# A change to a kernel

A Trainium2 kernel in Tile for eight cores. Each change is traced through the code before it is run; then its result is given, and at the end why.

## The inputs

From the reference program:

~~~python
D_MODEL = 1024
BATCH = 1
SEQ = 1024
DEPTH = 2
DIFF_HEADS = 4
DIFF_QK_DIM = 32
DIFF_V_DIM = 2 * DIFF_QK_DIM
ATTN_BLOCK = 128
DIL_HEADS = 6
DIL_HEAD_DIM = 64
DIL_PATTERNS = ((128, 1), (512, 4), (2048, 16))
DIL_BLOCK = 128
SSD_HEADS = 6
SSD_HEAD_DIM = 64
SSD_GROUPS = 2
SSD_HEADS_PER_GROUP = SSD_HEADS // SSD_GROUPS
SSD_STATE = 128
SSD_CONV = 4
SSD_CHUNK = 128
SSD_INNER = SSD_HEADS * SSD_HEAD_DIM
SSD_XBC = SSD_INNER + 2 * SSD_GROUPS * SSD_STATE
DIFF_WIDTH = DIFF_HEADS * DIFF_V_DIM
DIL_WIDTH = DIL_HEADS * DIL_HEAD_DIM
MIX_WIDTH = DIFF_WIDTH + DIL_WIDTH + SSD_INNER
IN_SIZES = (DIFF_HEADS * 2 * DIFF_QK_DIM, DIFF_HEADS * 2 * DIFF_QK_DIM, DIFF_WIDTH,
            DIL_WIDTH, DIL_WIDTH, DIL_WIDTH,
            SSD_INNER, SSD_XBC, SSD_HEADS)
IN_WIDTH = sum(IN_SIZES)
IN_OFFSETS = tuple(sum(IN_SIZES[:i + 1]) for i in range(len(IN_SIZES) - 1))
D_FF = 2816
FFN_CONV = 3
ROPE_THETA = 10000.0
NORM_EPS = 1e-6
~~~

The reference program's inputs, by name, type and shape, before any split over the cores:

~~~text
x: bfloat16 [1, 1024, 1024]
pre_mix_norm: bfloat16 [2, 1024]
w_in: bfloat16 [2, 1024, 3206]
diff_lambda: bfloat16 [2, 4, 32]
diff_head_norm: bfloat16 [2, 64]
ssd_conv_w: bfloat16 [2, 4, 896]
ssd_conv_b: bfloat16 [2, 896]
ssd_dt_bias: bfloat16 [2, 6]
ssd_A_log: bfloat16 [2, 6]
ssd_D: bfloat16 [2, 6]
ssd_norm: bfloat16 [2, 384]
w_out: bfloat16 [2, 1024, 1024]
post_mix_norm: bfloat16 [2, 1024]
pre_ffn_norm: bfloat16 [2, 1024]
ffn_up: bfloat16 [2, 1024, 5632]
ffn_conv_w: bfloat16 [2, 3, 5632]
ffn_conv_b: bfloat16 [2, 5632]
ffn_down: bfloat16 [2, 2816, 1024]
post_ffn_norm: bfloat16 [2, 1024]
~~~

## The kernel

This version passes the check below.

~~~python
import math
from contextlib import ExitStack
import numpy as np
import ml_dtypes
import concourse.bass as bass
from concourse import mybir
BF = mybir.dt.bfloat16
HF = mybir.dt.float16
F32 = mybir.dt.float32
A = mybir.AluOpType
F = mybir.ActivationFunctionType
X = mybir.AxisListType.X
PSUM = bass.MemoryType.PSUM
GROUPS = [list(range(8))]
D = 1024
S = 1024
DFF = 2816
FC = 352
FT = (128, 128, 96)
NEG = -1.0e30
EPS = 1e-6
bf16 = ml_dtypes.bfloat16
DBG = None
def input_shard_spec():
    return {"x": (None, ("core_a", "core_b", "hbm"), None)}
def _tables():
    r = np.arange(128)
    pos = np.arange(S, dtype=np.float64)
    tabs = np.zeros((2, 128, 2, S))
    qsc = np.zeros((2, 128, 1))
    perm = np.zeros((2, 128, 128))
    for t in range(2):
        half = 16 if t == 0 else 32
        inv = np.exp(-math.log(10000.0) * np.arange(half) / half)
        d = r % (2 * half)
        ang = pos[None, :] * inv[d % half][:, None]
        c, s = np.cos(ang), np.sin(ang)
        s = np.where((d < half)[:, None], -s, s)
        scale = (2 * half) ** -0.5
        valid = np.ones(128) if t else ((r < 32) | (r >= 96)).astype(np.float64)
        qsc[t, :, 0] = scale * valid
        tabs[t, :, 0] = c
        tabs[t, :, 1] = s
        perm[t, r ^ half, r] = 1.0
    def mult(dist, t):
        if t == 0:
            return (dist >= 0).astype(np.int64)
        c = ((dist <= 128).astype(np.int64) + ((dist % 4 == 0) & (dist <= 512)) + ((dist % 16 == 0) & (dist <= 2048)))
        return np.where(dist >= 0, c, 0)
    j = np.arange(S)
    maskq = np.zeros((2, 128, S))
    for t in range(2):
        cq = mult(7 * 128 + r[:, None] - j[None, :], t)
        maskq[t] = np.where(cq > 0, np.log(np.maximum(cq, 1)), NEG)
    eye = np.eye(128)
    sq = np.stack([(r[:, None] <= r[None, :]).astype(np.float64), eye], axis=1)
    fsq = np.stack([(r[:, None] <= r[None, :]), (r[:, None] > r[None, :]), np.ones((128, 128))], axis=1)
    sel = np.zeros((8, 80))
    for c in range(8):
        for a in range(8):
            for b in range(8):
                sel[c, a * 8 + b] = float(a < b < c)
            sel[c, 64 + a] = float(a < c)
            sel[c, 72 + a] = float(a == c - 1)
    return dict(
        tabs=tabs.astype(np.float16), perm=perm.astype(np.float16), maskq=maskq.astype(np.float32), qsc=qsc.astype(np.float32),
        sq=sq.astype(bf16), eye=eye.astype(np.float16), fsq=fsq.astype(np.float32), sel=sel.astype(np.float32),
    )
def kernel(tc, ins, outs):
    nc = tc.nc
    T = {k: nc.inline_tensor(v, name=f"const_{k}") for k, v in _tables().items()}
    pid = nc.sync.partition_id()
    typ = nc.sync.snap(pid // 4)
    SYNC = mybir.DependencyInfo(mybir.DependencyClass.Sync, mybir.DependencyReason.DATA)
    NOSYNC = mybir.DependencyInfo(mybir.DependencyClass.NoSync, mybir.DependencyReason.DATA)
    def dbg(name, ap):
        if DBG is not None:
            DBG(tc, name, ap)
    def after(inst, *prev, info=SYNC):
        for p_ in prev:
            tc.add_manual_dep(inst.ins, p_.ins.name, info, reason="order")
    class Tables:
        cur = None
        load = None
        used = []
    def table(name):
        i = nc.scalar.preload_act_table_set(name)
        after(i, *Tables.used, info=NOSYNC)
        if Tables.load is not None:
            after(i, Tables.load, info=NOSYNC)
        Tables.load, Tables.used = i, []
    def act(out, in_, func, **kw):
        i = nc.scalar.activation(out, in_, func, **kw)
        if func in (F.Exp, F.Ln, F.Silu):
            after(i, Tables.load, info=NOSYNC)
            Tables.used.append(i)
        return i
    EXPSET, SILUSET = "natural_log_exp_and_others", "silu_and_others"
    with ExitStack() as es:
        cp = es.enter_context(tc.tile_pool(name="cp", bufs=1))
        wp = es.enter_context(tc.tile_pool(name="wp", bufs=1))
        hpool = es.enter_context(tc.tile_pool(name="hp", bufs=1))
        sp = es.enter_context(tc.tile_pool(name="sp", bufs=2))
        psum = {}
        nphase = [0]
        def phase(nb):
            if "st" in psum:
                psum["st"].close()
            st = psum["st"] = ExitStack()
            i_ = nphase[0]
            nphase[0] += 1
            psum["b"] = st.enter_context(tc.tile_pool(name=f"pb{i_}", bufs=nb, space=PSUM, reuse_waits="tile"))
            psum["s"] = st.enter_context(tc.tile_pool(name=f"ps{i_}", bufs=8 - 2 * nb, space=PSUM, reuse_waits="tile"))
        phase(2)
        def warm(n, width=128):
            pw = small([128, width])
            for _ in range(n):
                nc.tensor.matmul(pw[:], lhsT=ident, rhs=ident[:, 0:width], start=True, stop=True)
        def big(shape=(128, 1024), dt=F32):
            return psum["b"].tile(list(shape), dt, tag="big", name="big")
        def small(shape, dt=F32):
            return psum["s"].tile(list(shape), dt, tag="sm", name="sm")
        def lnexp(ss, n, cols, tag):
            ln = sp.tile([128, cols], F32, name=f"ln_{tag}")
            act(ln[:], ss, F.Ln, bias=eps[:], scale=1.0 / n)
            rs = sp.tile([128, cols], F32, name=f"rs_{tag}")
            act(rs[:], ln[:], F.Exp, scale=-0.5)
            return rs
        xin = cp.tile([128, D], BF, name="xin")
        nc.sync.dma_start(out=xin[:], in_=ins["x"][0])
        grow = cp.tile([128, 128], BF, name="grow")
        nc.vector.memset(grow[:], 0.0)
        table(EXPSET)
        eye = cp.tile([128, 128], HF, name="eye")
        nc.scalar.dma_start(out=eye[:], in_=T["eye"][:])
        ident = eye[:]
        sq = cp.tile([128, 2, 128], BF, name="sq")
        nc.scalar.dma_start(out=sq[:], in_=T["sq"][:])
        causT, identb = (sq[:, i, :] for i in range(2))
        crow = cp.tile([128, 128], BF, name="crow")
        nc.vector.memset(crow[:], 0.0)
        nc.sync.dma_start(out=grow[0:16, :], in_=ins["pre_mix_norm"][:, :].rearrange("l (a b) -> (l a) b", b=128))
        nc.sync.dma_start(out=grow[16:32, :], in_=ins["pre_ffn_norm"][:, :].rearrange("l (a b) -> (l a) b", b=128))
        nc.sync.dma_start(out=crow[0:56, :], in_=ins["ssd_conv_w"].rearrange("l c (a b) -> (l c a) b", b=128))
        eps = cp.tile([128, 1], F32, name="eps")
        nc.vector.memset(eps[:], EPS)
        one = cp.tile([128, 1], F32, name="one")
        nc.vector.memset(one[:], 1.0)
        gpt = small([128, 32], BF)
        nc.tensor.transpose(gpt[:], grow[0:32, :], identb[0:32, 0:32])
        gT = cp.tile([128, 32], F32, name="gT")
        nc.vector.tensor_copy(gT[:], gpt[:])
        W = [dict(), dict()]
        def load_qkv(l, which, *gate):
            if "qkv" not in W[l]:
                W[l]["qkv"] = wp.tile([128, 8, 3, 2, 64], BF, name="wqkv")
            w = W[l]["qkv"]
            src = ins["w_in"][l]
            for i, (d0, e0, e1) in enumerate(((0, 256, 64), (256, 384, 64), (512, 512, 64))):
                if i not in which:
                    continue
                offa = nc.sync.snap(pid * 64 + d0 + typ * (e0 + pid * e1))
                offb = nc.sync.snap(offa + typ * 64)
                for q, o in enumerate((offa, offb)):
                    after(nc.sync.dma_start(out=w[:, :, i, q, :], in_=src[:, bass.ds(o, 64)].rearrange("(k p) c -> p k c", p=128)), *gate)
        def load_ssd(l, *gate):
            w = wp.tile([128, 8, 1286], BF, name="wssd")
            for c0, c1 in ((384, 1286), (0, 384)):
                after(nc.sync.dma_start(out=w[:, :, c0:c1], in_=ins["w_in"][l][:, 1920 + c0:1920 + c1].rearrange("(k p) c -> p k c", p=128)), *gate)
            W[l]["ssd"] = w
        def load_out(l, *gate):
            w = wp.tile([128, 8, 1024], BF, name="wout")
            for h in range(2):
                after(nc.sync.dma_start(out=w[:, 4 * h:4 * h + 4, :], in_=ins["w_out"][l, 512 * h:512 * h + 512].rearrange("(k p) c -> p k c", p=128)), *gate)
            W[l]["out"] = w
        def load_up(l, *gate):
            w = wp.tile([128, 8, 2, FC], BF, name="wup")
            for gv in range(2):
                o = nc.sync.snap(pid * FC + gv * DFF)
                after(nc.sync.dma_start(out=w[:, :, gv, :], in_=ins["ffn_up"][l][:, bass.ds(o, FC)].rearrange("(k p) c -> p k c", p=128)), *gate)
            W[l]["up"] = w
        def load_down(l, fp, *gate):
            w = fp.tile([128, 8, 3, 1024], BF, name="wdown")
            for j in range(3):
                n = FT[j]
                after(nc.sync.dma_start(out=w[:n, :, j, :], in_=ins["ffn_down"][l].rearrange("(r c) d -> c r d", r=8)[j * 128:j * 128 + n]), *gate)
            W[l]["down"] = w
        load_qkv(0, (0, 1))
        x = cp.tile([128, D], F32, name="x")
        xb = cp.tile([128, D], BF, name="xin")
        def sumsq(src_halves, tag):
            ss = sp.tile([128, 2], F32, name=f"ss_{tag}")
            for h, s_ in enumerate(src_halves):
                jk = sp.tile([128, 512], BF, name="junk")
                nc.scalar.activation(jk[:], s_, F.Square, accum_out=ss[:, h:h + 1])
            tot = sp.tile([128, 1], F32, name=f"sst_{tag}")
            nc.vector.tensor_add(tot[:], ss[:, 0:1], ss[:, 1:2])
            return tot
        last_h = [None]
        def make_h(ss, goff, xsrc):
            rs = lnexp(ss[:], D, 1, "h")
            xn = sp.tile([128, D], HF, name="xnorm", bufs=1)
            hts = []
            tiles = [hpool.tile([128, 8, 2, 128], HF, name=f"HT{i}") for i in range(4)]
            with tc.collective(replica_groups=GROUPS, shared_outs=[t[:] for t in tiles], sems=4) as cc:
                incs = []
                for h in range(2):
                    c = slice(512 * h, 512 * h + 512)
                    nc.vector.tensor_scalar(xn[:, c], xsrc[:, c], rs[:], None, op0=A.mult)
                    pt = small([128, 4, 128], HF)
                    for k in range(4):
                        nc.tensor.transpose(pt[:, k, :], xn[:, (4 * h + k) * 128:(4 * h + k + 1) * 128], ident)
                    ht = hpool.tile([128, 4, 128], HF, name=f"hT{h}")
                    last_h[0] = nc.vector.tensor_mul(ht[:], pt[:], gT[:, goff + 4 * h:goff + 4 * h + 4].unsqueeze(2).broadcast_to([128, 4, 128]))
                    hts.append(ht)
                    for i in (2 * h, 2 * h + 1):
                        incs.append(cc.remote_dma_broadcast_einops(
                            tiles[i][:].rearrange("p r k t -> p r (k t)"),
                            ht[:, 2 * (i % 2):2 * (i % 2) + 2, :].rearrange("p k t -> p (k t)"),
                            remote_sem=cc.sems[i], repeat="R p f -> S p R f"))
                for i in range(4):
                    cc.wait_inc(cc.sems[i], incs[i], acquire=[tiles[i][:]])
                trig = cc.last_trigger
            return hts, tiles, trig
        def allgather(pool, src, n, name, dt=BF):
            t = pool.tile([128, 8, n], dt, name=name)
            with tc.collective(replica_groups=GROUPS, shared_outs=[t[:]], sems=1) as cc:
                inc = cc.remote_dma_broadcast_einops(t[:], src, remote_sem=cc.sems[0], repeat="R p f -> S p R f")
                cc.wait_inc(cc.sems[0], inc, acquire=[t[:]])
                trig = cc.last_trigger
            return t, trig
        def post_norm(pm, gain, last=False):
            ss = sp.tile([128, 2], F32, name="ss_a")
            mg = hpool.tile([128, D], F32, name="mg")
            tot = sp.tile([128, 1], F32, name="sst_a")
            for h in range(2):
                jk = sp.tile([128, 512], BF, name="junk")
                nc.scalar.activation(jk[:], pm[h][:], F.Square, accum_out=ss[:, h:h + 1])
            nc.vector.tensor_mul(mg[:, 0:512], pm[0][:], gain[:, 0:512])
            nc.vector.tensor_add(tot[:], ss[:, 0:1], ss[:, 1:2])
            nc.vector.tensor_mul(mg[:, 512:1024], pm[1][:], gain[:, 512:1024])
            rs = lnexp(tot[:], D, 1, "p")
            ss = sp.tile([128, 2], F32, name="ss_b")
            for h in range(2):
                c = slice(512 * h, 512 * h + 512)
                dst = xb if last else x
                nc.vector.scalar_tensor_tensor(dst[:, c], mg[:, c], rs[:], x[:, c], op0=A.mult, op1=A.add)
                if not last:
                    jk = sp.tile([128, 512], BF, name="junk")
                    nc.scalar.activation(jk[:], x[:, c], F.Square, accum_out=ss[:, h:h + 1])
            if last:
                return None
            tot = sp.tile([128, 1], F32, name="sst_b")
            nc.vector.tensor_add(tot[:], ss[:, 0:1], ss[:, 1:2])
            return tot
        ss = sumsq([xin[:, 0:512], xin[:, 512:1024]], "b")
        H0 = make_h(ss, 0, xin)
        nc.vector.tensor_copy(x[:], xin[:])
        h0 = last_h[0]
        gate0 = [h0]
        def load(dst, src, *gate):
            after(nc.sync.dma_start(out=dst, in_=src), *(gate or gate0))
        qsc = cp.tile([128, 1], F32, name="qsc")
        load(qsc[:], T["qsc"][bass.ds(typ, 1)].rearrange("o p b -> (o p) b"))
        perm = cp.tile([128, 128], HF, name="perm")
        load(perm[:], T["perm"][bass.ds(typ, 1)].rearrange("o p b -> (o p) b"))
        load_qkv(0, (2,), h0)
        tabs = cp.tile([128, 2, S], HF, name="tabs")
        load(tabs[:], T["tabs"][bass.ds(typ, 1)].rearrange("o p a b -> (o p) a b"))
        maskq = cp.tile([128, S], F32, name="maskq")
        load(maskq[:], T["maskq"][bass.ds(typ, 1)].rearrange("o p b -> (o p) b"))
        load_ssd(0, h0)
        brow = cp.tile([1, 2, 896], BF, name="brow")
        load(brow[:], ins["ssd_conv_b"][:, :].unsqueeze(0))
        sel = cp.tile([128, 80], F32, name="sel")
        load(sel[:], T["sel"][bass.ds(pid, 1)].rearrange("o b -> (o b)").partition_broadcast(128))
        fsq = cp.tile([128, 3, 128], F32, name="fsq")
        load(fsq[:], T["fsq"][:])
        ones65 = cp.tile([128, 128], HF, name="ones65")
        nc.vector.memset(ones65[:], 1.0)
        cpt = small([128, 56], BF)
        nc.tensor.transpose(cpt[:], crow[0:56, :], identb[0:56, 0:56])
        cT = cp.tile([128, 56], F32, name="cT")
        nc.vector.tensor_copy(cT[:], cpt[:])
        def bcast(name, ap, n, dt=BF):
            t = cp.tile([128, n], dt, name=name)
            load(t[:], ap.partition_broadcast(128))
            return t
        P = [dict(), dict()]
        def load_params(l):
            p = P[l]
            p["dtb"] = bcast(f"dtb{l}", ins["ssd_dt_bias"][l], 6)
            p["al"] = bcast(f"alog{l}", ins["ssd_A_log"][l], 6)
            p["D"] = bcast(f"ssdD{l}", ins["ssd_D"][l], 6)
            p["ssdn"] = bcast(f"ssdn{l}", ins["ssd_norm"][l], 384)
            p["dh"] = bcast(f"dhn{l}", ins["diff_head_norm"][l], 64)
            p["lm"] = bcast(f"lam{l}", ins["diff_lambda"][l].rearrange("a b -> (a b)"), 128)
        def load_norms(l):
            p = P[l]
            p["pmn"] = bcast(f"pmn{l}", ins["post_mix_norm"][l], D)
            p["pfn"] = bcast(f"pfn{l}", ins["post_ffn_norm"][l], D)
            fr = p["fr"] = cp.tile([4, 2, FC], BF, name=f"frow{l}")
            for gv in range(2):
                o = nc.sync.snap(pid * FC + gv * DFF)
                load(fr[0:3, gv, :], ins["ffn_conv_w"][l][:, bass.ds(o, FC)])
                load(fr[3:4, gv, :], ins["ffn_conv_b"][l:l + 1, bass.ds(o, FC)])
        def derive_mix(l):
            p = P[l]
            li = 0.8 - 0.6 * math.exp(-0.3 * l)
            lp = cp.tile([128, 2, 32], F32, name=f"lp{l}")
            lv = p["lm"][:].rearrange("p (a b c) -> p a b c", a=2, b=2)
            nc.vector.tensor_mul(lp[:], lv[:, :, 0, :], lv[:, :, 1, :])
            ls = cp.tile([128, 2], F32, name=f"ls{l}")
            nc.vector.reduce_sum(ls[:], lp[:], axis=X)
            p["dhn"] = cp.tile([128, 64], F32, name=f"dhg{l}")
            nc.vector.tensor_scalar_mul(p["dhn"][:], p["dh"][:], 1.0 - li)
            ea = cp.tile([128, 6], F32, name=f"ea{l}")
            le = cp.tile([128, 2], F32, name=f"le{l}")
            p["A"] = cp.tile([128, 6], F32, name=f"A{l}")
            p["nlam"] = cp.tile([128, 1], F32, name=f"nlam{l}")
            def exps():
                act(ea[:], p["al"][:], F.Exp)
                act(le[:], ls[:], F.Exp)
            def fin_A():
                nc.vector.tensor_scalar_mul(p["A"][:], ea[:], -1.0)
            def fin_lam():
                nc.vector.scalar_tensor_tensor(p["nlam"][:], le[:, 0:1], -1.0, le[:, 1:2], op0=A.mult, op1=A.add)
                nc.vector.tensor_scalar_add(p["nlam"][:], p["nlam"][:], -li)
            return exps, fin_A, fin_lam
        def derive_ffn(l):
            p = P[l]
            fr = p["fr"]
            pt = small([128, 6, 4], BF)
            t = cp.tile([128, 6, 4], F32, name=f"fT{l}")
            for gv in range(2):
                for j in range(3):
                    n = FT[j]
                    nc.tensor.transpose(pt[:n, 3 * gv + j, :], fr[:, gv, 128 * j:128 * j + n], identb[0:4, 0:4])
            nc.vector.tensor_copy(t[:, 0:6:3, :], pt[:, 0:6:3, :])
            nc.vector.tensor_copy(t[:, 1:6:3, :], pt[:, 1:6:3, :])
            nc.vector.tensor_copy(t[:96, 2:6:3, :], pt[:96, 2:6:3, :])
            p["fT"] = t
        diags = [None, None]
        def make_diags(l, *gate):
            dg = cp.tile([128, 4, 7, 128], HF, name="cdiag")
            for m in range(7):
                w4 = cT[:, 28 * l + m:28 * l + 28:7]
                i_ = nc.gpsimd.tensor_mul(dg[:, :, m, :], ident.unsqueeze(1).broadcast_to([128, 4, 128]), w4.unsqueeze(2).broadcast_to([128, 4, 128]))
                after(i_, *gate)
            diags[l] = dg
        make_diags(0)
        load_params(0)
        for l in range(2):
            p, w = P[l], W[l]
            if l == 0:
                hts, HT, trig_h = H0
            else:
                hts, HT, trig_h = make_h(ss, 8, x)
                warm(5)
            if l == 1:
                table(SILUSET)
            mxs = ExitStack()
            mp = mxs.enter_context(tc.tile_pool(name=f"mx{l}", bufs=1, reuse_waits="tile"))
            order = tc.manual_schedule(engines={mybir.EngineType.PE, mybir.EngineType.Activation, mybir.EngineType.DVE})
            order.__enter__()
            wq, wssd = w["qkv"], w["ssd"]
            raw = [mp.tile([128, S], HF, name=f"PT{i}", bufs=2)[:] for i in range(2)]
            qk = [mp.tile([128, S], HF, name=f"qk{i}") for i in range(2)]
            QT, KT = qk
            pqk = []
            mneg = mp.tile([128, 8, 2], F32, name="mneg")
            den = mp.tile([128, 8, 2], F32, name="den")
            osrc = mp.tile([128, 8, 128], HF, name="osrc")
            V = mp.tile([128, 8, 128], HF, name="V")
            def proj_qk(c, mid=None):
                pq = big((128, 2, 512))
                for k in range(8):
                    if k == 4 and mid is not None:
                        mid()
                    for i in range(2):
                        nc.tensor.matmul(pq[:, i, :], lhsT=wq[:, k, i].rearrange("p a b -> p (a b)"), rhs=HT[k // 2][:, 4 * c:4 * c + 4, k % 2, :], start=(k == 0), stop=(k == 7), skip_group_check=True)
                pqk.append(pq)
                cs = slice(512 * c, 512 * c + 512)
                nc.scalar.activation(raw[0][:, cs], pq[:, 0, :], F.Copy, scale=qsc[:])
                nc.scalar.activation(raw[1][:, cs], pq[:, 1, :], F.Copy)
            def rope(c):
                cs = slice(512 * c, 512 * c + 512)
                for i in range(2):
                    pw = small([128, 512])
                    nc.tensor.matmul(pw[:], lhsT=perm[:], rhs=raw[i][:, cs], start=True, stop=True)
                    t1 = mp.tile([128, 512], HF, name="ropet1", bufs=2)
                    nc.vector.tensor_mul(t1[:], raw[i][:, cs], tabs[:, 0, cs])
                    t2 = mp.tile([128, 512], HF, name="ropet2", bufs=2)
                    nc.vector.tensor_mul(t2[:], pw[:], tabs[:, 1, cs])
                    nc.vector.tensor_add(qk[i][:, cs], t1[:], t2[:])
            def proj_v(t0, t1, pv=None, c0=None):
                if pv is None:
                    pv, c0 = small([128, 4, 128]), t0
                for t in range(t0, t1):
                    for k in range(8):
                        nc.tensor.matmul(pv[:, t - c0, :], lhsT=HT[k // 2][:, t, k % 2, :], rhs=wq[:, k, 2].rearrange("p a b -> p (a b)"), start=(k == 0), stop=(k == 7))
                return pv, c0
            def evac_v(pv, c0):
                nc.scalar.activation(V[:, c0:c0 + 4, :], pv[:], F.Copy)
            Pq, PTs, Sc = {}, {}, {}
            def score_mm(qb):
                n = (qb + 1) * 128
                if n <= 512:
                    b = big((128, 2, 512))
                    pss = [b[:, 0, :], b[:, 1, :]]
                else:
                    pss = [big()[:, :], big()[:, :]]
                for k0 in range(0, n, 512):
                    kn = min(512, n - k0)
                    for a in range(2):
                        nc.tensor.matmul(pss[a][:, k0:k0 + kn], lhsT=QT[64 * a:64 * a + 64, qb * 128:qb * 128 + 128], rhs=KT[64 * a:64 * a + 64, k0:k0 + kn], start=True, stop=True)
                sc = mp.tile([128, 2, S if qb > 1 else 128 * (qb + 1)], F32, name="sc" if qb > 1 else f"sc{qb}", bufs=2 if qb > 1 else 1)
                Sc[qb] = (sc, pss)
            def score_max(qb, a):
                n = (qb + 1) * 128
                sc, pss = Sc[qb]
                nc.vector.tensor_tensor_reduce(out=sc[:, a, :n], in0=pss[a][:, :n], in1=maskq[:, (7 - qb) * 128:], scale=-1.0, scalar=-NEG, op0=A.add, op1=A.min, accum_out=mneg[:, qb, a:a + 1])
            def score(qb):
                score_mm(qb)
                score_max(qb, 0)
                score_max(qb, 1)
            def expo(qb, a=None):
                n = (qb + 1) * 128
                if a in (0, None):
                    Pq[qb] = mp.tile([128, 2, S], HF, name="pq", bufs=3)
                sc, pq = Sc[qb][0], Pq[qb]
                for a_ in ((0, 1) if a is None else (a,)):
                    act(pq[:, a_, :n], sc[:, a_, :n], F.Exp, scale=-1.0, bias=mneg[:, qb, a_:a_ + 1], accum_out=den[:, qb, a_:a_ + 1])
            def trans(qb):
                pq = Pq.pop(qb)
                nb = qb + 1
                PTs[qb] = []
                if qb < 4:
                    pt = small([128, 2, nb, 128], HF)
                    PT = mp.tile([128, 2, nb, 128], HF, name="PT1", bufs=2)
                    for a in range(2):
                        for kb in range(nb):
                            nc.tensor.transpose(pt[:, a, kb, :], pq[:, a, kb * 128:kb * 128 + 128], ident)
                        PTs[qb].append(PT[:, a])
                    nc.scalar.activation(PT[:], pt[:], F.Copy)
                    return
                for a in range(2):
                    pt = small([128, nb, 128], HF)
                    PT = mp.tile([128, nb, 128], HF, name=f"PT{a}", bufs=2)
                    for kb in range(nb):
                        nc.tensor.transpose(pt[:, kb, :], pq[:, a, kb * 128:kb * 128 + 128], ident)
                    if a == 0:
                        nc.scalar.activation(PT[:], pt[:], F.Copy)
                    else:
                        nc.vector.tensor_copy(PT[:], pt[:])
                    PTs[qb].append(PT[:])
            def av(qb):
                PT = PTs.pop(qb)
                rd = sp.tile([128, 2, 1], F32, name="rden")
                nc.vector.reciprocal(rd[:], den[:, qb, :].unsqueeze(2))
                po = small([128, 2, 64])
                for a in range(2):
                    for kb in range(qb + 1):
                        nc.tensor.matmul(po[:, a, :], lhsT=PT[a][:, kb, :], rhs=V[:, kb, 64 * a:64 * a + 64], start=(kb == 0), stop=(kb == qb))
                nc.vector.tensor_mul(osrc[:, qb, :].rearrange("p (a d) -> p a d", a=2), po[:], rd[:].broadcast_to([128, 2, 64]))
            def mt(shape, dt_, name):
                return mp.tile(list(shape), dt_, name=name)
            xs = mt([128, 7, 132], HF, "xs")
            siz = mt([128, 384], HF, "siz")
            dtx = mt([128, 6], F32, "dtx")
            cvs = mt([128, 7, 128], HF, "cvs")
            xn = mt([128, 5, 128], HF, "xn")
            xh = xn[:, 0:3, :].rearrange("p a (b c) -> p (a b) c", b=2)
            dt, a_, nab, edt, ldt, tot_ = (mt([128, 6], F32, n_) for n_ in ("dt", "a_", "nab", "edt", "ldt", "tot"))
            ag = mt([128, 6, 128], HF, "ag")
            eac = mt([128, 12], F32, "eac")
            st8 = mt([128, 396], BF, "st8")
            xdt = mt([128, 6, 64], HF, "xdt")
            yd = mt([128, 6, 64], F32, "yd")
            G = mt([128, 6, 128], BF, "G")
            R = {}
            def ssd_proj(mid=None):
                hs = mt([128, 7, 3], HF, "hs")
                for m0, m1 in ((0, 4), (4, 7)):
                    px = small([128, 4, 128])
                    for m in range(m0, m1):
                        for k in range(8):
                            nc.tensor.matmul(px[:, m - m0, :], lhsT=wssd[:, k, 384 + m * 128:384 + (m + 1) * 128], rhs=hts[k // 4][:, k % 4, :], start=(k == 0), stop=(k == 7))
                    nc.vector.tensor_copy(hs[:, m0:m1, :], px[:, 0:m1 - m0, 125:128])
                    nc.scalar.activation(xs[:, m0:m1, 3:131], px[:, 0:m1 - m0, :], F.Copy)
                    if m0 == 0 and mid is not None:
                        mid()
                R["halo"], R["trig"] = allgather(mp, hs[:].rearrange("p a b -> p (a b)"), 21, "halo", HF)
            def ssd_pz():
                pz = R["pz"] = small([128, 390])
                for k in range(8):
                    nc.tensor.matmul(pz[:, 0:384], lhsT=hts[k // 4][:, k % 4, :], rhs=wssd[:, k, 0:384], start=(k == 0), stop=(k == 7))
                for k in range(8):
                    nc.tensor.matmul(pz[:, 384:390], lhsT=hts[k // 4][:, k % 4, :], rhs=wssd[:, k, 1280:1286], start=(k == 0), stop=(k == 7))
                nc.vector.tensor_add(dtx[:], pz[:, 384:390], p["dtb"][:])
                nc.vector.scalar_tensor_tensor(nab[:], dtx[:], -1.0, dtx[:], op0=A.mult, op1=A.min)
            def ssd_siz():
                act(siz[:], R["pz"][:, 0:384], F.Silu)
            def ssd_halo():
                hpd = mt([128, 21, 8], F32, "hpd")
                nc.vector.tensor_mul(hpd[:], R["halo"][:].rearrange("p r f -> p f r"), sel[:, 72:80].unsqueeze(1).broadcast_to([128, 21, 8]))
                with nc.allow_low_precision("one nonzero term"):
                    nc.vector.reduce_sum(xs[:, :, 0:3], hpd[:].rearrange("p (a b) r -> p a b r", a=7), axis=X)
            def ssd_conv(mid=None):
                R["mix"] = derive_mix(l)
                pcv = big((128, 8, 128))
                for m in range(7):
                    if m == 2 and mid is not None:
                        mid()
                    nc.tensor.matmul(pcv[:, m, :], lhsT=brow[:, l, 128 * m:128 * m + 128], rhs=ones65[0:1, :], start=True, stop=False)
                    for j in range(4):
                        nc.tensor.matmul(pcv[:, m, :], lhsT=diags[l][:, j, m, :], rhs=xs[:, m, j:j + 128], start=False, stop=(j == 3))
                if l == 0:
                    table(SILUSET)
                    ssd_siz()
                act(cvs[:], pcv[:, 0:7, :], F.Silu)
                table(EXPSET)
                act(edt[:], nab[:], F.Exp)
                act(ldt[:], edt[:], F.Ln, bias=one[:])
                R["mix"][0]()
            def ssd_D():
                nc.gpsimd.tensor_mul(yd[:], xh, p["D"][:].unsqueeze(2).broadcast_to([128, 6, 64]))
            def ssd_dt():
                R["mix"][1]()
                nc.vector.scalar_tensor_tensor(dt[:], dtx[:], 0.0, ldt[:], op0=A.max, op1=A.add)
                nc.vector.tensor_mul(a_[:], dt[:], p["A"][:])
                nc.gpsimd.tensor_mul(ag[:], fsq[:, 1:2, :].broadcast_to([128, 6, 128]), a_[:].unsqueeze(2).broadcast_to([128, 6, 128]))
            def ssd_ptn():
                ptn = small([128, 5, 128], HF)
                for m in range(5):
                    nc.tensor.transpose(ptn[:, m, :], cvs[:, m, :], ident)
                nc.vector.tensor_copy(xn[:], ptn[:])
            def ssd_pc():
                pc = small([128, 18])
                for i in range(3):
                    nc.tensor.matmul(pc[:, 6 * i:6 * i + 6], lhsT=fsq[:, i, :], rhs=a_[:], start=True, stop=True)
                act(eac[:], pc[:, 0:12], F.Exp)
                R["pc"] = pc
            def ssd_xd():
                pc = R["pc"]
                nc.vector.tensor_copy(tot_[:], pc[:, 12:18])
                nc.vector.tensor_copy(st8[:, 384:390], tot_[:])
                nc.vector.tensor_sub(st8[:, 390:396], tot_[:], st8[:, 384:390])
                nc.vector.tensor_mul(xdt[:], xh, dt[:].unsqueeze(2).broadcast_to([128, 6, 64]))
                xdd = R["xdd"] = mt([128, 6, 64], BF, "xdd")
                nc.vector.tensor_mul(xdd[:], xdt[:], eac[:, 6:12].unsqueeze(2).broadcast_to([128, 6, 64]))
            def ssd_state():
                xdd = R["xdd"]
                pst = small([128, 2, 192])
                for g in range(2):
                    nc.tensor.matmul(pst[:, g, :], lhsT=xn[:, 3 + g, :], rhs=xdd[:, 3 * g:3 * g + 3, :].rearrange("p a b -> p (a b)"), start=True, stop=True)
                nc.scalar.activation(st8[:, 0:384], pst[:].rearrange("p a b -> p (a b)"), F.Copy)
                R["sta"], R["trig"] = allgather(mp, st8[:], 396, "sta")
            def ssd_cb():
                pcb = small([128, 2, 128])
                for g in range(2):
                    nc.tensor.matmul(pcb[:, g, :], lhsT=cvs[:, 3 + g, :], rhs=cvs[:, 5 + g, :], start=True, stop=True)
                cbm = R["cbm"] = mt([128, 2, 128], BF, "cbm")
                nc.vector.tensor_mul(cbm[:], pcb[:], causT.unsqueeze(1).broadcast_to([128, 2, 128]))
            def ssd_decay():
                pl = big((128, 8, 128))
                for h in range(6):
                    nc.tensor.matmul(pl[:, h, :], lhsT=ag[:, h, :], rhs=causT, start=True, stop=True)
                E = R["E"] = mt([128, 6, 128], BF, "E")
                act(E[:], pl[:, 0:6, :], F.Exp)
            def ssd_yd():
                pyd = small([128, 6, 64])
                for h in range(6):
                    nc.tensor.matmul(pyd[:, h, :], lhsT=G[:, h, :], rhs=xdt[:, h, :], start=True, stop=True)
                nc.vector.tensor_add(yd[:], yd[:], pyd[:])
            def ssd_weights():
                sta = R["sta"]
                tt = mt([128, 8, 6], F32, "tt")
                nc.vector.tensor_add(tt[:], sta[:, :, 384:390], sta[:, :, 390:396])
                wt = mt([128, 8, 6, 8], F32, "y")
                nc.vector.tensor_mul(wt[:], tt[:].rearrange("p j h -> p h j").unsqueeze(1).broadcast_to([128, 8, 6, 8]), sel[:, 0:64].rearrange("p (c j) -> p c j", c=8).unsqueeze(2).broadcast_to([128, 8, 6, 8]))
                ws = mt([128, 8, 6], F32, "ws")
                nc.vector.reduce_sum(ws[:], wt[:], axis=X)
                we = R["we"] = mt([128, 8, 6], F32, "we")
                act(we[:], ws[:], F.Exp)
            def ssd_we():
                sta, we = R["sta"], R["we"]
                nc.vector.tensor_mul(we[:], we[:], sel[:, 64:72].unsqueeze(2).broadcast_to([128, 8, 6]))
                pr = R["pr"] = sta[:, :, 0:384].rearrange("p c (a b) -> p c a b", a=6)
                for c in range(6):
                    nc.gpsimd.tensor_mul(pr[:, c], pr[:, c], we[:, c, :].unsqueeze(2).broadcast_to([128, 6, 64]))
            def ssd_prev():
                pr, we = R["pr"], R["we"]
                for c in (6, 7):
                    nc.vector.tensor_mul(pr[:, c], pr[:, c], we[:, c, :].unsqueeze(2).broadcast_to([128, 6, 64]))
            def ssd_G():
                E, cbm = R["E"], R["cbm"]
                for g in range(2):
                    nc.gpsimd.tensor_mul(G[:, 3 * g:3 * g + 3, :], E[:, 3 * g:3 * g + 3, :], cbm[:, g:g + 1, :].broadcast_to([128, 3, 128]))
            def ssd_out1():
                pr = R["pr"]
                ppv = small([128, 384])
                for n_, c in enumerate((0, 6, 7, 1, 2, 3, 4, 5)):
                    nc.tensor.matmul(ppv[:], lhsT=identb, rhs=pr[:, c].rearrange("p a b -> p (a b)"), start=(n_ == 0), stop=(n_ == 7))
                prev = R["prev"] = mt([128, 384], BF, "prev")
                nc.scalar.activation(prev[:], ppv[:], F.Copy)
            def ssd_out2():
                prev = R["prev"]
                pyo = small([128, 6, 64])
                for g in range(2):
                    nc.tensor.matmul(pyo[:, 3 * g:3 * g + 3, :].rearrange("p a b -> p (a b)"), lhsT=cvs[:, 5 + g, :], rhs=prev[:, 192 * g:192 * g + 192], start=True, stop=True)
                y = mt([128, 6, 64], F32, "y")
                nc.vector.tensor_mul(y[:], pyo[:], eac[:, 0:6].unsqueeze(2).broadcast_to([128, 6, 64]))
                nc.vector.tensor_add(y[:], y[:], yd[:])
                yf = R["yf"] = y[:].rearrange("p a b -> p (a b)")
                nc.vector.tensor_mul(yf, yf, siz[:])
                ssg = mt([128, 2], F32, "ssg")
                for g in range(2):
                    jk = sp.tile([128, 512], BF, name="junk")
                    nc.scalar.activation(jk[:, :192], yf[:, 192 * g:192 * g + 192], F.Square, accum_out=ssg[:, g:g + 1])
                R["rsg"] = lnexp(ssg[:], 192, 2, "g")
            osd = mt([128, 384], HF, "osd")
            def ssd_out3():
                yf, rsg = R["yf"], R["rsg"]
                for g in range(2):
                    gs = slice(192 * g, 192 * g + 192)
                    nc.vector.scalar_tensor_tensor(osd[:, gs], yf[:, gs], rsg[:, g:g + 1], p["ssdn"][:, gs], op0=A.mult, op1=A.mult)
                dbg(f"osd{l}", osd[:])
            od = mp.tile([128, 4, 64], F32, name="od")
            oq = mp.tile([128, 4, 64], F32, name="oq")
            sso = mp.tile([128, 4], F32, name="sso")
            odb = mp.tile([128, 4, 64], HF, name="odb")
            odf = odb[:].rearrange("p a b -> p (a b)")
            kidx = [5, 6, 7, 2, 3, 4, 0, 1]
            mT = [mp.tile([128, n_, 128], HF, name=f"mT{i_}") for i_, n_ in enumerate((3, 3, 2))]
            og = mp.tile([128, 8, 128], HF, name="og")
            srcs = []
            srcs.extend([osd[:, 0:128], osd[:, 128:256], osd[:, 256:384], og[:, 4, :], og[:, 5, :], og[:, 6, :], odf[:, 0:128], odf[:, 128:256]])
            pmx = []
            def tr(a0, a1, g):
                pt = small([128, 4, 128], HF)
                for i in range(a0, a1):
                    nc.tensor.transpose(pt[:, i - a0, :], srcs[i], ident)
                nc.vector.tensor_copy(mT[g][:], pt[:, 0:a1 - a0, :])
            def om(i, c):
                nc.tensor.matmul(pmx[c][:], lhsT=mT[i // 3][:, i % 3, :], rhs=w["out"][:, kidx[i], 512 * c:512 * c + 512], start=(i == omo[0]), stop=(i == omo[-1]), skip_group_check=True)
            def weights():
                gate0[0] = R["trig"]
                if l == 0:
                    load_norms(0)
                load_out(l, R["trig"])
                load_up(l, R["trig"])
                if l == 0:
                    load_params(1)
                    load_norms(1)
                    load_qkv(1, (0, 1, 2), R["trig"])
            def exchange():
                dbg(f"osrc{l}", osrc[:].rearrange("p a b -> p (a b)"))
                with tc.collective(replica_groups=GROUPS, shared_outs=[og[:]], sems=1) as cc:
                    inc = cc.remote_dma_broadcast_einops(og[:], osrc[:], remote_sem=cc.sems[0], rearrange="R P S F -> S P R F")
                    cc.wait_inc(cc.sems[0], inc, acquire=[og[:]])
                pmx.extend([small([128, 512]) for _ in range(2)])
            def combine1():
                nc.vector.scalar_tensor_tensor(od[:], og[:, 0:4, 64:128], p["nlam"][:], og[:, 0:4, 0:64], op0=A.mult, op1=A.add)
                nc.vector.tensor_mul(oq[:], od[:], od[:])
                nc.vector.reduce_sum(sso[:], oq[:], axis=X)
                R["rso"] = lnexp(sso[:], 64, 4, "o")
            def combine2():
                for h in range(4):
                    nc.vector.scalar_tensor_tensor(odb[:, h, :], od[:, h, :], R["rso"][:, h:h + 1], p["dhn"][:], op0=A.mult, op1=A.mult)
                dbg(f"od{l}", odb[:].rearrange("p a b -> p (a b)"))
            omo = (0, 1, 2, 3, 4, 5, 6, 7)
            if l == 0:
                proj_qk(0)
                proj_qk(1, lambda: rope(0))
                evac_v(*proj_v(0, 4))
                rope(1)
                v1 = proj_v(4, 8)
                score(7)
                evac_v(*v1)
                expo(7)
                def first():
                    score_mm(6)
                    score_max(6, 0)
                ssd_proj(first)
                weights()
                score_max(6, 1)
                trans(7)
                ssd_pz()
                expo(6)
                ssd_halo()
                ssd_conv()
                score(5)
                av(7)
                ssd_dt()
                ssd_ptn()
                expo(5, 0)
                ssd_pc()
                trans(6)
                ssd_xd()
                ssd_D()
                expo(5, 1)
                ssd_state()
                load_ssd(1, R["trig"])
                R["mix"][2]()
                score(4)
                av(6)
                trans(5)
                expo(4)
                ssd_cb()
                ssd_decay()
                score(3)
                av(5)
                trans(4)
                ssd_weights()
                expo(3)
                score(2)
                av(4)
                ssd_we()
                ssd_G()
                trans(3)
                expo(2)
                score(1)
                score(0)
                av(3)
            else:
                ssd_proj()
                ssd_pz()
                ssd_siz()
                proj_qk(0)
                ssd_halo()
                proj_qk(1, lambda: rope(0))
                ssd_conv(lambda: rope(1))
                score(7)
                evac_v(*proj_v(0, 4))
                ssd_dt()
                ssd_ptn()
                expo(7, 0)
                score_mm(6)
                score_max(6, 0)
                ssd_pc()
                ssd_xd()
                expo(7, 1)
                score_max(6, 1)
                evac_v(*proj_v(4, 8))
                ssd_D()
                ssd_state()
                weights()
                R["mix"][2]()
                trans(7)
                expo(6)
                score(5)
                ssd_cb()
                ssd_decay()
                trans(6)
                ssd_weights()
                expo(5)
                score(4)
                av(7)
                ssd_we()
                ssd_G()
                trans(5)
                expo(4)
                score(3)
                av(6)
                trans(4)
                expo(3)
                score(2)
                av(5)
                score(1)
                trans(3)
                expo(2)
                score(0)
                av(4)
            ssd_prev()
            expo(1)
            expo(0)
            ssd_out1()
            trans(2)
            ssd_yd()
            ssd_out2()
            if l == 1:
                av(3)
            trans(1)
            trans(0)
            ssd_out3()
            warm(10)
            av(2)
            av(1)
            av(0)
            tr(0, 3, 0)
            warm(8)
            exchange()
            for i in range(3):
                om(i, 0)
                om(i, 1)
            combine1()
            tr(3, 6, 1)
            for i in range(3, 6):
                om(i, 0)
                om(i, 1)
            combine2()
            tr(6, 8, 2)
            for c in range(2):
                om(6, c)
                om(7, c)
            warm(70)
            mxs.close()
            ss = post_norm(pmx, p["pmn"])
            order.__exit__(None, None, None)
            dbg(f"x{l}", x[:])
            phase(3)
            hts, HT, trig_f = make_h(ss, 16 + 8 * l, x)
            derive_ffn(l)
            warm(24)
            table(SILUSET)
            if l == 0:
                make_diags(1, trig_f)
            ffs = ExitStack()
            fp = ffs.enter_context(tc.tile_pool(name=f"ff{l}", bufs=1, reuse_waits="tile"))
            load_down(l, fp, trig_f)
            wup, wd, fT = w["up"], w["down"], p["fT"]
            aTs = [fp.tile([128, 8, 128], BF, name=f"aT{j}") for j in range(3)]
            pu = {}
            order = [(0, 0), (1, 0), (0, 1), (1, 1), (0, 2), (1, 2)]
            with tc.collective(replica_groups=GROUPS, shared_outs=[t[:] for t in aTs], sems=3) as cc:
                def conv(gv, j):
                    n = FT[j]
                    u = pu.pop((gv, j))
                    f_ = fT[:n, 3 * gv + j, :]
                    acc = fp.tile([128, S], F32, name="acc", bufs=3)
                    nc.scalar.activation(acc[:n, :], u[:n, :], F.Identity, scale=f_[:, 2:3], bias=f_[:, 3:4])
                    nc.vector.scalar_tensor_tensor(acc[:n, 1:], u[:n, :S - 1], f_[:, 1:2], acc[:n, 1:], op0=A.mult, op1=A.add)
                    nc.vector.scalar_tensor_tensor(acc[:n, 2:], u[:n, :S - 2], f_[:, 0:1], acc[:n, 2:], op0=A.mult, op1=A.add)
                    return acc
                def mmul(gv, j, k):
                    n = FT[j]
                    for c in range(2):
                        nc.tensor.matmul(pu[(gv, j)][:n, 512 * c:512 * c + 512], lhsT=wup[:, k, gv, 128 * j:128 * j + n], rhs=HT[k // 2][:, 4 * c:4 * c + 4, k % 2, :], start=(k == 0), stop=(k == 7), skip_group_check=True)
                for gj in order[:2]:
                    pu[gj] = big()
                for k in range(8):
                    for gj in order[:2]:
                        mmul(*gj, k)
                sgs = {}
                incs = []
                for i, (gv, j) in enumerate(order):
                    if i >= 2:
                        pu[(gv, j)] = big()
                        for k in range(8):
                            mmul(gv, j, k)
                    n = FT[j]
                    acc = conv(gv, j)
                    if gv == 0:
                        sg = fp.tile([128, S], BF, name="sg", bufs=2)
                        act(sg[:n, :], acc[:n, :], F.Silu)
                        sgs[j] = sg
                    else:
                        at = fp.tile([128, 8, 128], BF, name=f"at{j}")
                        nc.vector.tensor_mul(at[:n].rearrange("p a b -> p (a b)"), sgs[j][:n, :], acc[:n, :])
                        incs.append(cc.remote_dma_broadcast_einops(aTs[j][:n], at[:n], remote_sem=cc.sems[j], rearrange="R P S F -> S P R F"))
                table(EXPSET)
                for j in range(3):
                    cc.wait_inc(cc.sems[j], incs[j], acquire=[aTs[j][:]])
                trig_a = cc.last_trigger
            pd = [small([128, 512]) for _ in range(2)]
            for j in range(3):
                n = FT[j]
                for r, c in ([(r, c) for r in range(8) for c in range(2)] if j < 2 else [(r, c) for c in range(2) for r in range(8)]):
                        nc.tensor.matmul(pd[c][:], lhsT=aTs[j][:n, r, :], rhs=wd[:n, r, j, 512 * c:512 * c + 512], start=(j == 0 and r == 0), stop=(j == 2 and r == 7), skip_group_check=True)
            if l == 0:
                warm(70)
            ffs.close()
            ss = post_norm(pd, p["pfn"], last=(l == 1))
            if l == 0:
                phase(2)
            dbg(f"xf{l}", x[:])
        psum["st"].close()
        outg = [hpool.tile([128, 8, 256], BF, name=f"HT{i}") for i in range(4)]
        with tc.collective(replica_groups=GROUPS, shared_outs=[t[:] for t in outg], sems=4) as cc:
            incs = []
            for i in range(4):
                incs.append(cc.remote_dma_broadcast_einops(outg[i][:], xb[:, 256 * i:256 * i + 256], remote_sem=cc.sems[i], repeat="R p f -> S p R f"))
            for i in range(4):
                cc.wait_inc(cc.sems[i], incs[i], acquire=[outg[i][:]])
        for i in range(4):
            nc.sync.dma_start(out=outs[0][0][:, 256 * i:256 * i + 256].rearrange("(r p) f -> p r f", p=128), in_=outg[i][:])
~~~

## The check

Each version is built for the chip and then run in the instruction-level simulator with its race detector on. The run must end, and the outputs must be finite and agree with the reference within bounds. A version can fail by a data race, a semaphore race, a deadlock, NaN or inf, wrong values, a read of memory that it has not written, or a refusal by the build. The simulator fills memory that was never written with NaN and refuses most reads of bytes that still belong to an earlier tile. Tile gives a tile its slot at its first write; tiles of one tag take their slots in the order in which the code first writes them, while other ready work may be reordered; a deadlock over slots is found when the kernel is built. The race detector takes semaphore waits and drains, with what follows from them, as order. Queue order serves between TensorE's matmuls and transposes, except in the row-tile case below; on another engine it does not order a compute instruction's write after an earlier compute instruction's read, whatever the distance. It also counts as data races, when nothing orders them, two engines on one PSUM bank and 32-partition quadrant, reads included; two matmuls from different row tiles of one tiling mode into one bank and quadrant; and two Pool instructions in which different Q7 cores both read or both write the same 16 partitions, the cores being counted from each operand's start partition. A wait on an engine's compute instruction covers its earlier compute instructions. Most reads of SBUF or PSUM bytes last written under another tensor's name are refused, padding included.

## Change 1, to the kernel above

~~~diff
--- before.py
+++ after.py
@@ -4,6 +4,7 @@
 import ml_dtypes
 import concourse.bass as bass
 from concourse import mybir
+from concourse.libnrt import PhysicalAddress, get_dma_mask_from_physical, logical_to_physical_core_id
 BF = mybir.dt.bfloat16
 HF = mybir.dt.float16
 F32 = mybir.dt.float32
@@ -877,11 +878,21 @@
             dbg(f"xf{l}", x[:])
         psum["st"].close()
         outg = [hpool.tile([128, 8, 256], BF, name=f"HT{i}") for i in range(4)]
+        same = all(logical_to_physical_core_id(c, 0, trn_type="TRN2") == logical_to_physical_core_id(c, 1, trn_type="TRN2") for c in range(128))
         with tc.collective(replica_groups=GROUPS, shared_outs=[t[:] for t in outg], sems=4) as cc:
-            incs = []
-            for i in range(4):
-                incs.append(cc.remote_dma_broadcast_einops(outg[i][:], xb[:, 256 * i:256 * i + 256], remote_sem=cc.sems[i], repeat="R p f -> S p R f"))
-            for i in range(4):
-                cc.wait_inc(cc.sems[i], incs[i], acquire=[outg[i][:]])
+            for arm in tc.SwitchCoreId([mybir.EngineType.Pool], n=128 if same else 512):
+                rank = arm.logical % 8
+                to = logical_to_physical_core_id(arm.logical - rank, arm.node_id_4, trn_type="TRN2")
+                mask = get_dma_mask_from_physical(arm.pa.phys, to)
+                pa = PhysicalAddress.from_phys(to)
+                for i in range(4):
+                    cc.remote_dma(outg[i][:, rank, :], xb[:, 256 * i:256 * i + 256], remote_sem=cc.sems[i], pid=pa.pnc, routing_id=pa.rid, dma_engine_mask=mask)
+                if rank == 0:
+                    for i in range(4):
+                        total = 0
+                        for r in range(8):
+                            fr = logical_to_physical_core_id(arm.logical + r, arm.node_id_4, trn_type="TRN2")
+                            total += bin(get_dma_mask_from_physical(fr, to)).count("1")
+                        cc.wait_inc(cc.sems[i], total, acquire=[outg[i][:]])
         for i in range(4):
             nc.sync.dma_start(out=outs[0][0][:, 256 * i:256 * i + 256].rearrange("(r p) f -> p r f", p=128), in_=outg[i][:])
~~~

### Trace

1. Inventory of the diff.
Hunk 1 imports `PhysicalAddress`, `get_dma_mask_from_physical` and `logical_to_physical_core_id`; no memory is touched.
Hunk 2, first line: `same` compares core maps for node parities 0 and 1 and selects 128 or 512 arms.
Hunk 2, send: four `remote_dma_broadcast_einops` calls become, per arm of `tc.SwitchCoreId([mybir.EngineType.Pool], ...)`, four `cc.remote_dma` calls into `outg[i][:, rank, :]` at one destination `to`, on `cc.sems[i]`.
Hunk 2, wait: the four `cc.wait_inc` calls move under `if rank == 0:`, with a computed `total`.
Unaltered: the `outg` tiles (tags `HT0` to `HT3`, pool `hp`, bufs=1), `shared_outs`, `sems=4`, and the last loop of four `nc.sync.dma_start` into `outs[0][0]`.

2. Shapes and space. `outg[i]` is [128, 8, 256] BF, 8*256*2 = 4096 bytes per partition. The earlier tile of that tag is `HT{i}`, [128, 8, 2, 128] HF, also 8*2*128*2 = 4096 bytes. Space does not grow. The send writes `outg[i][:, rank, :]`, [128, 256], from `xb[:, 256*i:256*i+256]`, [128, 256]; both are BF. Shapes and dtypes agree, and the last dimension is contiguous on both sides.

3. Who is the destination? `rank = arm.logical % 8` and `to = logical_to_physical_core_id(arm.logical - rank, ...)`. For arm.logical = 0, rank is 0 and `to` is core 0. For arm.logical = 3, rank is 3 and `to` is core 0 again. For arm.logical = 7, `to` is core 0. For logical 8, rank is 0 and `to` is core 8. So in the group of eight, every core sends to logical core 0 only. This is a gather to one root. The removed call used `repeat="R p f -> S p R f"` over the replica group and delivered to all eight.

4. Are the writes on the root complete? On core 0, `outg[0]` receives slots r = 0, 1, ..., 7 from senders r, each 256 columns of 128 partitions. The same holds for i = 1, 2, 3. All 8*256 columns of every tile are written, in disjoint slots. With the out view `"(r p) f -> p r f"`, slot r goes to rows 128r to 128r+127 of columns 256i to 256i+255, as before the change. The root's data placement is right.

5. Does the root's count match? `total` adds, for r = 0 to 7, the popcount of `get_dma_mask_from_physical(fr, to)`. Sender r passes the mask from `arm.pa.phys` to the same `to`. If `arm.pa` is the arm's own address, `fr` for that r is the same core, so the masks agree and each engine in the mask stands for one increment. Whether `remote_dma` increments once per masked engine is not in the printed lines. The Trainium skill's DMA page explains that participating engines post their own completion increments, which fits a count by engines. Nothing printed contradicts it. A `total` above the increments that arrive would be a hang on the root, but no line shows one.

6. Semaphores on the other cores. `cc.sems[i]` is raised at the destination, core 0. Cores 1 to 7 receive no data increment and, with `if rank == 0:`, wait for none. No wait there is left unmet by this part, and the four semaphores are separate per i, so one tile's increments cannot satisfy another's wait. The handshake that lets senders start is hidden inside `tc.collective`, and its lines are not printed; no guess is made about it.

7. Engine legality. The arms run on Pool only. The remote transfer is SBUF to SBUF and no PSUM operand appears. `xb` is written by DVE in the final `post_norm` through `dst = xb if last else x`, before the arms in program order, so Tile has the producer recorded for the reads. The builder's treatment of `wait_inc` with `acquire` inside only some arms is not shown; a refusal there is possible but not demonstrated.

8. What do cores 1 to 7 do after the switch? The final loop is outside any arm:
`nc.sync.dma_start(out=outs[0][0][:, 256 * i:256 * i + 256]..., in_=outg[i][:])`
It has no condition on rank. On core 3 with i = 0 it reads all of `outg[0]`, 128 partitions by 8 slots by 256 columns. The question is who wrote those bytes on core 3. Its own arm writes into core 0's SBUF, since `to` is core 0. Senders 0, 1, 2 and 4 to 7 also use `to` = core 0. No local instruction writes `outg`: the only mentions are the tile call, `shared_outs`, the sends, the acquire and this read. So zero bytes of core 3's `outg[0]` are written under that tile.

9. What do the bytes hold instead? The slot of tag `HT0` with bufs=1 was last filled by the layer-1 FFN `make_h`, whose `tiles[i]` received the gathered normalised activations in HF. Those bytes are still there on cores 1 to 7 and belong to the earlier tile. The check states that the simulator refuses most such reads. The read on the sync queue does not depend on timing: whatever the order, no write comes later that could repair it. For i = 1, 2, 3 the situation is identical, and the same holds for cores 1, 2 and 4 to 7.

10. Could the acquire cover those cores? The `cc.wait_inc(..., acquire=[outg[i][:]])` lies under `if rank == 0:`, so it is emitted in arms of logical 0, 8, 16 and so on. Core 3's arm contains four sends and nothing else. Even an acquire by itself would carry no data there. If the refusal were absent, those cores' outputs would be old half-precision activations reinterpreted as bfloat16, so wrong values would follow.

11. Forecast. The root's gather looks consistent, but seven cores copy out tiles that nothing wrote on them, on every schedule. The refused read of an earlier tile's bytes is expected to be met first. Behind it come wrong values, if only the output comparison notices, and then a build refusal over the new switch and its partial waits.

Verdict before the run: it reads memory that it has not written, or goes out of bounds (chance of passing: 7 in 100).

### Result

The version read memory that it had not written, or went out of bounds.

~~~text
concourse.bass_interp.WorkerFailure: Worker process crashed during simulation: 2 (exit code 1), 3 (exit code 1), 4 (exit code 1), 6 (exit code 1), 7 (exit code 1)
Worker 2 raised RuntimeError: Attempt to read data for sbuf tensor HT0_2790 (id: 377) accessed memory that's potentially conflicting with
- HT0_2496 (line 205, id: 347)
(The other workers' errors are in this exception's `raised`, and on stderr.)
~~~

## Why change 1 failed

Another version passed the same check. Against the failing version:

~~~diff
--- before.py
+++ after.py
@@ -878,6 +878,8 @@
             dbg(f"xf{l}", x[:])
         psum["st"].close()
         outg = [hpool.tile([128, 8, 256], BF, name=f"HT{i}") for i in range(4)]
+        for t in outg:
+            nc.gpsimd.memset(t[:], 0.0)
         same = all(logical_to_physical_core_id(c, 0, trn_type="TRN2") == logical_to_physical_core_id(c, 1, trn_type="TRN2") for c in range(128))
         with tc.collective(replica_groups=GROUPS, shared_outs=[t[:] for t in outg], sems=4) as cc:
             for arm in tc.SwitchCoreId([mybir.EngineType.Pool], n=128 if same else 512):
~~~

Each arm sends only to `to = logical_to_physical_core_id(arm.logical - rank, ...)`, the core of rank 0, where the removed broadcast delivered to all eight. The closing loop `nc.sync.dma_start(out=outs[0][0]..., in_=outg[i][:])` stands outside the arms and runs on every core. On a core of rank 1 to 7 nothing writes `outg[i]`: no sender targets it and no local instruction does. Its slot, tag `HT0` with bufs=1, still holds the second layer's last gathered `HT0`. The read of `HT0_2790` therefore meets bytes of `HT0_2496`, and the simulator refuses. The rule is the check's own: most reads of bytes of an earlier tile are refused.

The repair's `nc.gpsimd.memset(t[:], 0.0)` gives each `outg` tile a write under its own name on every core, before the incoming slots. That ends the refusal but only silences it as to data: cores 1 to 7 now copy out zeros, while the root alone holds the gathered result. The passing run implies the comparison accepts that; the comparison's lines are not printed.

On a chip the code itself settles that the seven cores would store stale half-precision activations read as bfloat16, with no error; not run. Whether anyone consumes those seven outputs is not printed.

The trace in hindsight. Steps 8 and 9 decided it: the unconditional copy-out against destinations that are all rank 0, and the reused `HT0` slot. One clause is false: step 6 says that cores 1 to 7 "wait for none". The copy-out after the join waits on every core for the largest total announced over the arms, and the join pads the arms that announced less. On cores 1 to 7 that wait is therefore met with no data landed, and the read goes on to the stale bytes. Step 6's conclusion that no wait there is left unmet still holds. Step 10's hypothetical, "wrong values would follow", is not run, and the repaired version, whose seven cores output zeros, passed, so the comparison appears not to need those cores' outputs. Step 5's count rested on left-out lines; the repaired version keeps the same `total` and passes, which settles it for the simulator. Step 7's doubt about `acquire` inside some arms, and step 6's about the handshake, are settled likewise: the build accepted them and the version passes.

To carry over. When a broadcast becomes a gather to one root, list every later read of the receive tile that still runs on all cores, and find who writes those bytes on a core that is not the root.
